# A change to a kernel

A Trainium2 kernel in raw Bass. Each change is traced through the code before it is run; then its result is given, and at the end why.

## The inputs

From the reference program:

~~~python
D_MODEL = 1024
BATCH = 1
SEQ = 512
DEPTH = 1
DEC_BATCH = 8
DEC_SEQ = 4
PAST_LEN = 256
PAGE_SIZE = 128
HEAD_DIM = 64
N_HEADS_FOX = 8
N_HEADS_DIL = 8
W_FOX = N_HEADS_FOX * HEAD_DIM
W_DIL = N_HEADS_DIL * HEAD_DIM
D_MIX = W_FOX + W_DIL
N_IN = 3 * W_FOX + 3 * W_DIL + N_HEADS_FOX
DIL_CONFIGS = ((128, 1), (512, 4), (2048, 16))
MAX_WINDOW = 2048
Q_BLOCK = 128
N_BUCKETS = 32
MAX_DISTANCE = 2048
N_KEYS = 128
N_EXPERTS = N_KEYS * N_KEYS
PEER_HEADS = 8
PEER_TOPK = 16
D_QUERY = 256
PEER_BLOCK = 256
RMS_EPS = 1e-6
FORGET_BIAS_INIT = 3.0
kernel_name = "hymba_fox_dilated_peer_step"
_drawn_inputs = setup_inputs
def setup_inputs(seed: int = 0) -> dict:
    key = jax.random.key(seed)
    ks = jax.random.split(key, 24)
    f32 = jnp.float32
    n_pages = PAST_LEN // PAGE_SIZE
    n_used = DEC_BATCH * n_pages
    n_pool = n_used + max(1, n_used // 4)
    win_buf = min(MAX_WINDOW, PAST_LEN)
    def nrm(k, shape, scale):
        return jax.random.normal(k, shape, f32) * scale
    return {
        "x_prompt": nrm(ks[0], (BATCH, SEQ, D_MODEL), 1.0),
        "x_sample": nrm(ks[1], (DEC_BATCH, DEC_SEQ, D_MODEL), 1.0),
        "cache_k_fox": nrm(ks[2], (DEPTH, n_pool, PAGE_SIZE, N_HEADS_FOX, HEAD_DIM), 1.0),
        "cache_v_fox": nrm(ks[3], (DEPTH, n_pool, PAGE_SIZE, N_HEADS_FOX, HEAD_DIM), 1.0),
        "cache_logf_fox": jax.nn.log_sigmoid(FORGET_BIAS_INIT + nrm(ks[4], (DEPTH, n_pool, PAGE_SIZE, N_HEADS_FOX), 1.0)),
        "cache_k_win": nrm(ks[5], (DEPTH, DEC_BATCH, win_buf, N_HEADS_DIL, HEAD_DIM), 1.0),
        "cache_v_win": nrm(ks[6], (DEPTH, DEC_BATCH, win_buf, N_HEADS_DIL, HEAD_DIM), 1.0),
        "page_table": jax.random.permutation(ks[7], n_pool)[:n_used].reshape(DEC_BATCH, n_pages).astype(jnp.int32),
        "g_attn": 1.0 + nrm(ks[8], (DEPTH, D_MODEL), 0.02),
        "w_in": nrm(ks[9], (DEPTH, D_MODEL, N_IN), D_MODEL ** -0.5),
        "b_fgate": FORGET_BIAS_INIT + nrm(ks[10], (DEPTH, N_HEADS_FOX), 0.1),
        "g_out_fox": 1.0 + nrm(ks[11], (DEPTH, W_FOX), 0.02),
        "g_out_dil": 1.0 + nrm(ks[12], (DEPTH, W_DIL), 0.02),
        "w_out": nrm(ks[13], (DEPTH, D_MIX, D_MODEL), D_MIX ** -0.5),
        "rel_bias": nrm(ks[14], (N_BUCKETS, N_HEADS_DIL), 0.5),
        "g_ffn": 1.0 + nrm(ks[15], (DEPTH, D_MODEL), 0.02),
        "w_query": nrm(ks[16], (DEPTH, D_MODEL, PEER_HEADS * D_QUERY), D_MODEL ** -0.5),
        "sub_keys": nrm(ks[17], (DEPTH, 2, N_KEYS, D_QUERY // 2), (D_QUERY // 2) ** -0.5),
        "u_experts": nrm(ks[18], (DEPTH, N_EXPERTS, D_MODEL), D_MODEL ** -0.5),
        "v_experts": nrm(ks[19], (DEPTH, N_EXPERTS, D_MODEL), (PEER_HEADS * PEER_TOPK) ** -0.5),
        "g_final": 1.0 + nrm(ks[20], (D_MODEL,), 0.02),
    }
def setup_inputs(seed=0):
    import zlib
    import numpy as np
    out = dict(_drawn_inputs(seed))
    spreads = {}
    factors = {'g_out_fox': 16.925, 'g_out_dil': 17.678, 'g_ffn': 30.288, 'g_final': 8.715}
    for name, (base, spread) in spreads.items():
        noise = np.random.default_rng([zlib.crc32(name.encode()), seed]).standard_normal(out[name].shape)
        drawn = base * np.exp(spread * noise) if base else spread * noise
        out[name] = jnp.asarray(drawn.astype(out[name].dtype))
    for name, factor in factors.items():
        out[name] = (out[name] * factor).astype(out[name].dtype)
    return out
~~~

## The kernel

This version passes the check below. Parts that the changes do not touch are left out, as marked.

~~~python
import math
import numpy as np
import concourse.bass as bass
from concourse import mybir
from contextlib import ExitStack
F32 = mybir.dt.float32
F32R = mybir.dt.float32r
U32 = mybir.dt.uint32
BF16 = mybir.dt.bfloat16
ACT = mybir.ActivationFunctionType
ALU = mybir.AluOpType
AX = mybir.AxisListType
P = 128
D = 1024
# ... lines 15 to 23 left out
PAIRS = NH
# ... lines 25 to 37 left out
NSLOT = NH * TOPK
SG = P // NS
SR = NSLOT // SG
ROW = SG + 1
def rows(t):
    return P if t < TT - 1 else NS
def build(nc, A, O):
# ... lines 45 to 48 left out
    def sb(stack, name, shape, dt=F32, side="left"):
        return stack.enter_context(nc.sbuf_tensor(name, shape, dt, side=side))
# ... lines 51 to 59 left out
    with ctx:
# ... lines 61 to 82 left out
        def pipelined_norm(sems, source, row_of, slot_tiles, gain, stat, root, rtmp, sq, tp, hi, lo):
# ... lines 84 to 98 left out
            def half_split_hi(act):
                for n in range(HALVES):
# ... lines 101 to 103 left out
                    nc.scalar.activation(hi[:, k0:k0 + 4, t * P:t * P + r], tp[n % 3][:, :, :r], ACT.Copy).then_inc(split_hi, 1)
# ... lines 105 to 172 left out
        def token_rows_product(st, tag, xhi, xlo, w, wld, w_dram, w_tiles, evacuate, acc):
# ... lines 174 to 181 left out
            def on_scalar(act, chunks=range(w_tiles)):
                for chunk in chunks:
# ... lines 184 to 186 left out
                    nc.scalar.activation(whi[:, chunk % 2], w[:, chunk % 2], ACT.Copy).then_inc(hi_done, 1)
# ... lines 188 to 215 left out
        qkT = sb(attn, "qkT", [P, 2 * PAIRS, NT])
# ... lines 217 to 310 left out
        with ExitStack() as st:
# ... lines 312 to 337 left out
            def project_on_scalar(act):
                act.sem_inc(ev_done, 2)
                act.wait_ge(f_ld, 32)
                nc.scalar.activation(wfhi[:], wf[:], ACT.Copy).then_inc(f_hi, 1)
                def split(m, u):
                    act.wait_ge(wld[u], 16 * m + 16)
                    act.wait_ge(mm_done, 2 * m + u + 1)
                    nc.scalar.activation(whi[:, u], w[:, u], ACT.Copy).then_inc(hi_done, 1)
                def turn(m, last):
                    split(m, 1)
                    act.wait_ge(mm_done, 2 * m + 3)
                    nc.scalar.activation(qkT[:, 2 * m, :].rearrange("p (a b) -> p a b", a=2),
                                         zp[0][:, :, :HALF], ACT.Copy).then_inc(ev_done, 1)
# ... lines 351 to 357 left out
                    nc.scalar.activation(kz[:].rearrange("p (a b) -> p a b", a=2),
                                         zp[1][:, :, :HALF], ACT.Copy).then_inc(ev_done, 1)
# ... lines 360 to 533 left out
        with ExitStack() as st:
# ... lines 535 to 556 left out
            FOX = PAIRS // 2
            def unit(j, i, u):
                return 8 * j + 2 * i + u
            def staged(j):
                return 16 * (j // 2 + 1 if j < FOX else FOX // 2 + 2 * (j // 2 + 1 - FOX // 2))
# ... lines 562 to 592 left out
            def attend_on_sync(sp):
# ... lines 594 to 596 left out
                def stage(j):
                    for u in range(2):
# ... lines 599 to 601 left out
                        if j < FOX:
# ... lines 603 to 605 left out
                        if j >= FOX + 2:
                            sp.wait_ge(biased, unit(j - 2 - FOX, QB - 1, u) + 1)
# ... lines 608 to 613 left out
                sp.wait_ge(v_multiplied, 4 * TT)
                sp.dma_start(pt[:], A["page_table"]).then_inc(sam["pt"], 16)
                sp.dma_start(gO[:], A["g_out"]).then_inc(gO_ld, 16)
                sp.wait_ge(tiles_done, 32)
                sp.wait_ge(k_out, 32 * NH)
                sp.wait_ge(v_kept, 5 * TT)
                for kind, (prompt_out, sample_out) in enumerate(((O["vfp"], O["vfs"]), (O["vwp"], O["vws"]))):
                    sp.dma_start(prompt_out.rearrange("(t p) n -> p t n", p=P),
                                 v[:, 0:TT - 1, kind * 512:(kind + 1) * 512]).then_inc(v_out, 16)
                    sp.dma_start(sample_out, v[:NS, TT - 1, kind * 512:(kind + 1) * 512]).then_inc(v_out, 16)
                for j in range(2, PAIRS):
                    stage(j)
                sp.wait_ge(v_out, 64)
            def attend_on_tensor(pe):
                pe.wait_ge(const_ev, 2)
                def scores(j, i):
                    n = (i + 1) * P
                    if j == 0 and i < 2:
                        pe.wait_ge(v_kept, 4 * TT + 2 * i + 2)
                    for u in range(2):
                        here = unit(j, i, u)
                        if here >= 4:
                            pe.wait_ge(max_done, here - 3)
                    for u in range(2):
                        ch = slice(u * HD, (u + 1) * HD)
                        last = nc.tensor.matmul(S[i % 2 * 2 + u][:, :n], qkT[ch, 2 * j, i * P:(i + 1) * P], qkT[ch, 2 * j + 1, :n],
                                                start=True, stop=j >= FOX, skip_group_check=True)
                        if j >= FOX:
                            last.then_inc(s_mm, 1)
                    if j < FOX:
                        for u in range(2):
                            nc.tensor.matmul(S[i % 2 * 2 + u][:, i * P:n], identr[:], causalr[:, 0], start=False, stop=True,
                                             skip_group_check=True).then_inc(s_mm, 1)
                def turned_scores(j, i):
                    n = SEQ - i * P
                    if j == 0 and i == 0:
                        pe.wait_ge(v_kept, 5 * TT)
                        pe.wait_ge(f_dve, 11)
                    for u in range(2):
                        if unit(j, i, u) >= 2:
                            pe.wait_ge(e_done, unit(j, i, u) - 1)
                    for u in range(2):
                        ch = slice(u * HD, (u + 1) * HD)
                        nc.tensor.matmul(ST[u][:, :n], qkT[ch, 2 * j + 1, i * P:(i + 1) * P], qkT[ch, 2 * j, i * P:SEQ],
                                         start=True, stop=False, skip_group_check=True)
                    if j < FOX:
                        for u in range(2):
                            nc.tensor.matmul(ST[u][:, :P], identr[:], causalr[:, 1], start=False, stop=False, skip_group_check=True)
                    if i == 0:
                        pe.wait_ge(diag_done, 2 * j + 2)
                    for u in range(2):
                        nc.tensor.matmul(ST[u][:, :n], onesr[:], diag[:, j % 2, u, i:], start=False, stop=True,
                                         skip_group_check=True).then_inc(t_mm, 1)
                def values(j, i):
                    pe.wait_ge(e_done, unit(j, i, 1) + 1)
                    if i == 0 and j == 0:
                        pe.wait_ge(kn_done, NH + 1)
                        pe.wait_ge(ones_set, 1)
                    if i == 0 and j:
                        pe.wait_ge(moved, j)
                    for u in range(2):
                        ch = slice(u * HD, (u + 1) * HD)
                        nc.tensor.matmul(OT[ch, i * P:], v[:, i, (2 * j + u) * HD:(2 * j + u + 1) * HD], ET[:, u, at[i]:at[i + 1]],
                                         start=i == 0, stop=i == QB - 1, skip_group_check=True)
                    for u in range(2):
                        ch = slice(u * HD, (u + 1) * HD)
                        last = nc.tensor.matmul(DN[ch, i * P:], ones[:, :HD], ET[:, u, at[i]:at[i + 1]],
                                                start=i == 0, stop=i == QB - 1, skip_group_check=True)
                    last.then_inc(pv_mm, 1)
                for i in range(QB):
# ... lines 684 to 692 stand in the diff
            def attend_on_vector(dve):
                nc.vector.memset(ones[:], 1.0).then_inc(ones_set, 1)
                def maxima(j, i):
                    n = (i + 1) * P
                    for u in range(2):
                        if i == 0:
                            dve.wait_ge(stg[j % 2 * 2 + u], staged(j))
                        dve.wait_ge(s_mm, unit(j, i, u) + 1)
                        bias = bt[:, j % 2, u, :n] if j < FOX else bt[:, j % 2, u, SEQ - n:]
                        nc.vector.tensor_tensor_reduce(
                            out=S[i % 2 * 2 + u][:, :n], in0=S[i % 2 * 2 + u][:, :n], in1=bias, scale=-1.0, scalar=3.0e38,
                            op0=ALU.add, op1=ALU.min, accum_out=negm[:, j % 2, u, i:i + 1]).then_inc(max_done, 1)
                def diagonals(j):
                    if j >= FOX:
                        return
                    for u in range(2):
                        dve.wait_ge(max_done, unit(j, QB - 1, u) + 1)
                        if j >= 2:
                            dve.wait_ge(t_mm, unit(j - 2, QB - 1, u) + 1)
                        nc.vector.tensor_tensor(diag[:, j % 2, u], ident[:].unsqueeze(1).broadcast_to([P, QB, P]),
                                                negm[:, j % 2, u].unsqueeze(2).broadcast_to([P, QB, P]), ALU.mult).then_inc(diag_done, 1)
                def add_bias(j, i):
                    n = SEQ - i * P
                    for u in range(2):
                        here = unit(j, i, u)
                        dve.wait_ge(t_mm, here + 1)
                        nc.vector.tensor_tensor(ST[u][:, :n], ST[u][:, :n], bT[:, j % 2, u, :n], ALU.add).then_inc(biased, 1)
                def invert(j, part):
                    cols = slice(part * SEQ // 2, (part + 1) * SEQ // 2)
                    dve.wait_ge(moved, j + 1)
                    nc.vector.reciprocal(on[:, j % 2, cols], on[:, j % 2, cols]).then_inc(inv, 1)
                def keep(j):
                    dve.wait_ge(inv, 2 * (j + 1))
                    nc.vector.tensor_tensor(on[:, j % 2], o_raw, on[:, j % 2], ALU.mult).then_inc(normed, 1)
                def split_lo(j):
                    dve.wait_ge(o_hi, j + 1)
                    nc.vector.scalar_tensor_tensor(mid_lo[:, j, :SEQ], on[:, j % 2], gO[:, j:j + 1], mid_hi[:, j, :SEQ].bitcast(F32),
                                                   ALU.mult, ALU.subtract).then_inc(o_lo, 1)
                    if j % 4:
                        if j % 4 > 1:
                            dve.wait_ge(summed, j // 4 * 3 + j % 4 - 1)
                        nc.vector.tensor_tensor(sqsum[:, j // 4], sqsum[:, j // 4], sqt, ALU.add).then_inc(summed, 1)
                for i in range(QB):
                    maxima(0, i)
# ... lines 737 to 746 stand in the diff
                            keep(j - 1)
                        if i == 3 and j:
                            split_lo(j - 1)
                    if j + 1 < PAIRS:
                        diagonals(j + 1)
                invert(PAIRS - 1, 0)
                invert(PAIRS - 1, 1)
                keep(PAIRS - 1)
                split_lo(PAIRS - 1)
            def attend_on_scalar(act):
                act.wait_ge(const_ld, 16)
                nc.scalar.activation(causalr[:].rearrange("p a b -> p (a b)"), causal, ACT.Copy)
                nc.scalar.activation(identr[:], ident[:], ACT.Copy).then_inc(const_ev, 1)
                def diagonal(j, i):
                    for u in range(2):
                        act.wait_ge(max_done, unit(j, i, u) + 1)
                        act.wait_ge(t_mm, unit(j - 2, QB - 1, u) + 1)
                        last = nc.scalar.activation(diag[:, j % 2, u, i], ident[:], ACT.Copy, scale=negm[:, j % 2, u, i:i + 1])
                        if i == QB - 1:
                            last.then_inc(diag_done, 1)
                def split_hi(j):
                    act.wait_ge(normed, j + 1)
                    if j == 0:
                        act.wait_ge(gO_ld, 16)
                        act.wait_ge(f_out, 48)
                    if j % 4 > 1 or j == 5:
                        act.wait_ge(summed, j // 4 * 3 + j % 4 - 1)
                    nc.scalar.activation(sqt if j % 4 else sqsum[:, j // 4], on[:, j % 2], ACT.Square)
                    nc.scalar.activation(mid_hi[:, j, :SEQ], on[:, j % 2], ACT.Copy, scale=gO[:, j:j + 1]).then_inc(o_hi, 1)
                def move(j):
                    act.wait_ge(pv_mm, QB * (j + 1))
                    if j:
                        act.wait_ge(normed, j)
                    if j >= 2:
                        act.wait_ge(o_lo, j - 1)
                    nc.scalar.activation(on[:, j % 2], DN[:], ACT.Copy)
                    nc.scalar.activation(o_raw, OT[:], ACT.Copy).then_inc(moved, 1)
                for j in range(PAIRS):
                    if j:
                        move(j - 1)
                    for i in range(QB):
                        n = SEQ - i * P
                        for u in range(2):
                            here = unit(j, i, u)
                            if j and u == 0:
                                act.wait_ge(pv_mm, QB * (j - 1) + i + 1)
                            if j < FOX:
                                act.wait_ge(t_mm, here + 1)
                                nc.scalar.activation(ET[:, u, at[i]:at[i + 1]], ST[u][:, :n], ACT.Exp, bias=cumT[:, i, 2 * j + u:2 * j + u + 1],
                                                     scale=1.0 / SCALE8).then_inc(e_done, 1)
                            else:
                                act.wait_ge(biased, here - 8 * FOX + 1)
                                nc.scalar.activation(ET[:, u, at[i]:at[i + 1]], ST[u][:, :n], ACT.Exp, scale=1.0 / SCALE8).then_inc(e_done, 1)
                        if j + 1 >= FOX and j + 1 < PAIRS:
                            diagonal(j + 1, i)
                        if i == 2 and j:
                            split_hi(j - 1)
                move(PAIRS - 1)
                split_hi(PAIRS - 1)
        vw = sb(persistent, "vw", [P, GT, D], side="right")
        w_out = vw[:].rearrange("p (u c) (k n) -> p u (c k) n", u=2, n=256)
        h_loaded = sem("h_loaded")
        w_out_loaded = [late_sem(f"w_out_ld{u}") for u in range(2)]
        with ExitStack() as st:
            qd[1] = sb(st, "qd1", [P, 4, DEC_B, NS])
            scan_ones = sb(st, "sones", [P, PAST + DEC_S])
            o_s = sb(st, "o_s", [NS, D])
            sq_s = sb(st, "sq_s", [NS, 512])
            full_s = sb(st, "full_s", [P, KD, NS])
            hmask = sb(st, "hmask", [P, NH])
# ... lines 817 to 832 left out
            def sample_on_gpsimd(pool):
                pool.wait_ge(moved, PAIRS)
# ... lines 835 to 838 left out
            def sample_on_sync(sp):
                sp.wait_ge(max_done, PAIRS * 2 * QB)
                sp.wait_ge(biased, (PAIRS - FOX) * 2 * QB)
                for u in range(2):
                    sp.dma_start(w_out[:, u], A["w_out"][u]).then_inc(w_out_loaded[u], 16)
                sp.wait_ge(moved, PAIRS)
# ... lines 845 to 904 left out
            def sample_on_scalar(act):
# ... lines 906 to 911 left out
                for kind in range(2):
                    act.wait_ge(s["os"], 2 * kind + 2)
                    nc.scalar.activation(o_s[:, kind * 512:(kind + 1) * 512], OS[kind][:], ACT.Copy).then_inc(s["oev"], 1)
# ... lines 915 to 921 left out
                nc.scalar.activation(mid_hi[:, :, SEQ:], full_s[:], ACT.Copy).then_inc(s["turn"], 1)
            def sample_on_tensor(pe):
                def scores(i):
                    kind, g = units[i]
                    if g == 0:
                        pe.wait_ge(s["qd"], 8 * (kind + 1))
                    if i >= 2:
                        pe.wait_ge(s["l"], i - 1)
                    for c in range(4):
                        nc.tensor.matmul(SS[i % 2][:, PAST:], qd[kind][:, c, GB * g:GB * (g + 1), :],
                                         qkT[:, 2 * (kind * 4 + c) + 1, SEQ:], start=c == 0, stop=c == 3)
                    for bi in range(GB):
                        b = GB * g + bi
                        pe.wait_ge((kld, kwin)[kind][g], 16 * GB * (NPG, 1)[kind])
                        for c in range(4):
                            last = nc.tensor.matmul(SS[i % 2][NS * bi:NS * (bi + 1), :PAST], qd[kind][:, c, b, :], kc[:, b, c, :],
                                                    start=c == 0, stop=c == 3)
                    last.then_inc(s["s_mm"], 1)
                def select(i):
                    kind, g = units[i]
                    pe.wait_ge(s["om"], i + 1)
                    if i == 0:
                        pe.wait_ge(moved, PAIRS)
                    nc.tensor.matmul(OS[kind][:], sel[:, g], Om[:, i % 2], start=g == 0, stop=g == 1).then_inc(s["os"], 1)
                pe.wait_ge(max_done, PAIRS * 2 * QB)
                scores(0)
# ... lines 948 to 953 left out
                for i, (kind, g) in enumerate(units):
                    if i + 1 < 4:
                        scores(i + 1)
# ... lines 957 to 1020 left out
        eidx = sb(tables, "eidx", [P, SR + LOOK, ROW], U32)
        sgate = sb(tables, "sgate", [P, SR, ROW])
        hid = sb(tables, "hid", [P, SR, ROW])
        coef = sb(tables, "coef", [P, SR, ROW])
        sample_idx = sb(tables, "sample_idx", [NS, NSLOT], U32)
        spread_idx = sb(tables, "spread_idx", [P, SR, 1], U32)
        spread_gate = sb(tables, "spread_gate", [P, SR, 1])
# ... lines 1028 to 1054 left out
        with ExitStack() as st:
# ... lines 1056 to 1090 left out
            def _(act):
                def split(chunk):
# ... lines 1093 to 1095 left out
                    nc.scalar.activation(whi[:, chunk % 2], w_out[:, chunk % 2], ACT.Copy).then_inc(hi_done, 1)
# ... lines 1097 to 1102 left out
                for u in range(2):
                    act.wait_ge(w_q_loaded[u], 16)
                    nc.scalar.activation(q_hi[:, u], w_q[:, u], ACT.Copy).then_inc(q_split, 1)
# ... lines 1106 to 1185 left out
        def u_split_hi(act, m, i, r):
            act.wait_ge(u_load[r], (m - r) * (16 // UR) + 16)
            act.wait_ge(h_mm, m + 1)
            nc.scalar.activation(uhi[:, i], uw[:, r], ACT.Copy).then_inc(u_hi, 1)
# ... lines 1190 to 1230 left out
        LAST_DOTS = SR * ROW - FIRST_DOTS - IN_TURNS
        TAIL = FIRST_DOTS + IN_TURNS
        assert PAIR_ROWS == LOOK and 0 < LAST_DOTS <= 3 * (GX - 3)
        names = ("tr", "trev", "cut", "oh", "dist", "first", "mm", "ev", "part", "x2p", "tab", "idx", "dot", "hrow", "act")
        gs = {n: sem("g_" + n) for n in names}
        u_table, v_table = A["u_rows"], A["v_experts"].rearrange("n p d -> (n p) d")
        def request(pool, n, pairs=0):
# ... lines 1238 to 1244 left out
            if n >= LOOK:
                pool.wait_ge(gs["dot"], n - LOOK + 1 + PAIR_ROWS * ROW * pairs)
# ... lines 1247 to 1251 left out
        def last_fetch(pool, t):
# ... lines 1253 to 1257 left out
            pool.wait_ge(gs["dot"], users[-1] + 1)
# ... lines 1259 to 1262 left out
        def multiply(dve, to, b, out):
            nc.vector.tensor_tensor_reduce(out=buffers[to], in0=buffers[to], in1=x2p[:, b // SG], scale=1.0, scalar=0.0,
                                           op0=ALU.mult, op1=ALU.add, accum_out=out).then_inc(gs["dot"], 1)
        with ExitStack() as st:
# ... lines 1267 to 1288 left out
            with ExitStack() as scores:
                zp = ps(scores, "qzp", [P, 2, SEQ])
                sp_ = ps(scores, "qsp", [P, 8, NK])
            gate = ExitStack()
            gp = [ps(gate, f"ggp{i}", [P, 4, P]) for i in range(2)]
            x2p = ps(gate, "x2p", [P, 2, D])
# ... lines 1295 to 1299 left out
            def route_on_sync(sp):
# ... lines 1301 to 1314 left out
                for g in range(SG):
                    cols = slice(g * SR, (g + 1) * SR)
                    sp.dma_start(spread_idx[NS * g:NS * (g + 1), :, 0], sample_idx[:, cols]).then_inc(table_spread, 16)
                sp.wait_ge(table_prep, 3)
                for g in range(SG):
                    cols = slice(g * SR, (g + 1) * SR)
# ... lines 1321 to 1348 left out
            def route_on_scalar(act):
# ... lines 1350 to 1355 left out
                def split(n, u, j):
                    act.wait_ge(wld[u], 16 * j + 16)
                    act.wait_ge(qs["mm"], n + 1)
                    nc.scalar.activation(whi[:, u], w[:, u], ACT.Copy).then_inc(qs["hi"], 1)
                def turn(j, last):
                    for u in range(2):
# ... lines 1362 to 1364 left out
                        nc.scalar.activation(qT[:, u].rearrange("p (a b) -> p a b", a=2), zp[:, :, :HALF],
                                             ACT.Copy).then_inc(qs["ev"], 1)
# ... lines 1367 to 1370 left out
                        nc.scalar.activation(sc[:, u, 0:TT - 1], sp_[:, 0:TT - 1], ACT.Copy)
                        nc.scalar.activation(sc[:NS, u, TT - 1], sp_[:NS, TT - 1], ACT.Copy).then_inc(qs["sev"], 1)
# ... lines 1373 to 1383 left out
                for e in range(QX):
# ... lines 1385 to 1387 left out
                    if e < 2:
                        act.wait_ge(qs["sev"], 2 * NH + 1)
                        act.wait_ge(x2r_spread, 16 * SG)
                        nc.scalar.activation(x2p[:, e], x2r[:, e], ACT.Copy).then_inc(gs["x2p"], 1)
# ... lines 1392 to 1394 left out
                    if e >= MIX:
                        act.wait_ge(gs["tr"], e - MIX + 1)
                        nc.scalar.activation(slotT[:, e - MIX], tp, ACT.Copy).then_inc(gs["trev"], 1)
# ... lines 1398 to 1434 left out
            def route_on_vector(dve):
                nc.vector.memset(sc[:], 0.0).then_inc(qs["clr"], 1)
                nc.vector.memset(eidx[:, SR:], 0)
# ... lines 1438 to 1514 left out
                nc.vector.scalar_tensor_tensor(eidx[:, 0:SR, 0:SG], I1[:, 0].rearrange("p (g k) -> p g k", k=SG), float(NK),
# ... lines 1516 to 1521 left out
                nc.vector.tensor_copy(eidx[:, 0:SR, SG:], spread_idx[:]).then_inc(gs["tab"], 1)
# ... lines 1523 to 1557 left out
        names = ("a", "ahi", "alo", "vhi", "vlo", "vmm", "clear", "idx", "crow", "s0", "s1", "fetched", "init")
        xs = {n: sem("x_" + n) for n in names}
# ... lines 1560 to 1564 left out
        def fetch_v_row(pool, r, slot, b):
            if b == 0:
                pool.wait_ge(xs["idx"], r + 1)
            pool.wait_ge(xs["fetched"], r * ROW + b + 1)
# ... lines 1569 to 1571 left out
        def weigh(dve, c, par):
            nc.vector.tensor_tensor(hd[par][:, c].rearrange("p (c t) -> p c t", c=NCH),
                                    hd[par][:, c].rearrange("p (c t) -> p c t", c=NCH), gt[par][:, :, c], ALU.mult).then_inc(xs["a"], 1)
        def round_v(act, c):
            nc.scalar.activation(vhi[:, c], vw[:, c], ACT.Copy).then_inc(xs["vhi"], 1)
        def rest_of_v(dve, m, c):
            dve.wait_ge(xs["vhi"], m + 1)
            nc.vector.tensor_tensor(vlo[:, c], vw[:, c], vhi[:, c].bitcast(F32), ALU.subtract).then_inc(xs["vlo"], 1)
        def round_a(act, m, c, par):
            act.wait_ge(xs["a"], m + 1)
            nc.scalar.activation(ahi[:, c], hd[par][:, c], ACT.Copy).then_inc(xs["ahi"], 1)
        def rest_of_a(dve, m, c, par):
            dve.wait_ge(xs["ahi"], m + 1)
            nc.vector.tensor_tensor(alo[:, c], hd[par][:, c], ahi[:, c].bitcast(F32), ALU.subtract).then_inc(xs["alo"], 1)
# ... lines 1586 to 1652 left out
        def gate_on_vector(dve):
# ... lines 1654 to 1669 left out
            def dot(n, out, pair=0):
# ... lines 1671 to 1676 left out
            def keep(pair, half, n):
                done = FIRST_DOTS // ROW + half * ROW
                dve.wait_ge(gs["dot"], (done + n + PAIR_ROWS * pair) * ROW)
# ... lines 1680 to 1684 left out
            def turn(pair, half, last):
# ... lines 1686 to 1688 left out
                for i in range(GTI):
# ... lines 1690 to 1696 left out
                    while at < rows_here * ROW * (i + 1) // GTI:
                        q, b = divmod(at, ROW)
                        dot(FIRST_DOTS + half * ROW * ROW + at, hrow[:, q, b:b + 1], pair)
# ... lines 1700 to 1703 left out
            split_lo(G0 + 1, 1, 1)
            for i in range(AHEAD):
                build_one_hots(0, i)
            for n in range(FIRST_DOTS):
                dot(n, hid[:, n // ROW, n % ROW:n % ROW + 1])
            over_turns(dve, turn)
            for e in range(GX - 2):
                split_lo(NK - GX + e + 2, e % 2, (e + 2) % UR)
                for t in range(3 * e, min(3 * e + 3, LAST_DOTS)):
                    row, b = divmod(TAIL + t, ROW)
                    to = tail_buffer(t)
                    landings = len([n for n in range(TAIL) if n % LOOK == to]) + t // ROW + 1
                    dve.wait_ge(gathered[to], 16 * landings)
                    multiply(dve, to, b, hid[:, row, b:b + 1])
                if e == GX - 4:
                    dve.wait_ge(gs["dot"], SR * ROW)
                    nc.vector.tensor_copy(idx_row[:, 0:BR], eidx[:, 0:BR]).then_inc(xs["idx"], BR)
                    dve.sem_inc(xs["fetched"], ROW)
                    dve.wait_ge(stored[1], 16 * (NI + 1))
                    for c in range(GT):
                        rest_of_v(dve, c, c)
            dve.wait_ge(gs["act"], 1)
            nc.vector.tensor_tensor(coef[:], hid[:], sgate[:], ALU.mult)
            dve.wait_ge(gld[0], 32)
            for c in range(GT):
                weigh(dve, c, 0)
            for c in range(GT):
                rest_of_a(dve, c, c, 0)
        def gate_on_scalar(act):
            act.sem_inc(stored[0], 16)
            act.sem_inc(stored[1], 16)
            act.sem_inc(gs["first"], GR // 2)
            u_split_hi(act, G0 + 1, 1, 1)
            def first_one_hot(j, i):
                u, r = groups[i]
                act.wait_ge(gs["cut"], 2 * j + u + 1)
                act.wait_ge(gs["mm"], j * N2 + i + 1)
                for k in range(4):
                    last = nc.scalar.activation(oh[:, i % RING, k], iota[:], ACT.Abs, scale=-1.0,
                                                bias=chunkT[:, u, 1, 4 * r + k:4 * r + k + 1])
                last.then_inc(gs["dist"], 1)
                act.wait_ge(gs["dist"], j * (N2 // 2) + i // 2 + 1)
                nc.scalar.activation(oh[:, i % RING], oh[:, i % RING], ACT.Relu, scale=-1.0, bias=1.0).then_inc(gs["first"], 1)
            first_one_hot(0, 1)
            def turn(pair, half, last):
                j = 2 * pair + half
                def tile(i, part):
                    m = G0 + GTI * j + i
                    if part == 1:
                        hidden_gelu(act, m, i % 2, False)
                        u_split_hi(act, m + 2, i % 2, slot(half, i + 2))
                def store(j, u):
                    act.wait_ge(gs["ev"], j * N2 + (u + 1) * GR + 2)
                    act.dma_start(gate_dram[2 * j + u], gst[:, u]).then_inc(stored[u], 16)
                def group(i):
                    u, r = groups[i]
                    if r == 1 and u == 1:
                        store(j, 0)
                    if r == 0:
                        act.wait_ge(stored[u], 16 * j + 16)
                    act.wait_ge(gs["mm"], j * N2 + i + RING + 1)
                    nc.scalar.activation(gst[:, u, :, 4 * r:4 * r + 4].rearrange("p i t -> p t i"), gp[i % 2][:],
                                         ACT.Copy).then_inc(gs["ev"], 1)
                    if i % 2 and i + 2 < N2:
                        first_one_hot(j, i + 2)
                    elif i % 2 and not (last and half):
                        first_one_hot(j + 1, i + 2 - N2)
                interleave(tile, group)
                store(j, 1)
            over_turns(act, turn)
            for e in range(GX):
                hidden_gelu(act, NK - GX + e, e % 2)
                if e < GX - 2:
                    u_split_hi(act, NK - GX + e + 2, e % 2, (e + 2) % UR)
                if 1 <= e <= GT:
                    act.wait_ge(stored[0], 16 * (NI + 1))
                    act.wait_ge(vld[e - 1], 16)
                    round_v(act, e - 1)
                if e == GX - 3:
# ... lines 1783 to 1788 stand in the diff
                        round_a(act, c, c, 0)
        def gate_on_sync(sp):
            def turn(pair, half, last):
                j = 2 * pair + half
                for i in range(GTI):
                    u_fetch(sp, G0 + GTI * j + i + UR, slot(half, i))
                    if i:
                        store_hidden(sp, G0 + GTI * j + i - 1, (i - 1) % 2)
                store_hidden(sp, G0 + GTI * j + GTI - 1, (GTI - 1) % 2)
            over_turns(sp, turn)
            for e in range(UR, GX):
                u_fetch(sp, NK - GX + e, e % UR)
                if e == UR + 1:
                    sp.wait_ge(gs["dot"], TAIL)
                    for i in range(GT):
                        sp.dma_start(vw[:, i], A["v_experts"][i]).then_inc(vld[i], 16)
            for u in range(2):
                sp.wait_ge(stored[u], 16 * (NI + 1))
            for i in range(2):
                sp.wait_ge(ge_stored[i], 8 * 2 * GT + 16)
            sp.wait_ge(gs["cut"], 2 * NI)
            load_gates(sp, 0, 0)
            for i in range(GT):
                sp.wait_ge(xs["vlo"], i + 1)
                sp.dma_start(vw[:, i], A["v_experts"][GT + i]).then_inc(vld[i], 16)
            sp.wait_ge(u_lo, NK + 2)
            load_gates(sp, 1, 1)
        gate.close()
        hidden.close()
        with ExitStack() as st:
            va = {t: ps(st, f"va{t}", [P, 2, SEQ]) for t in (1, 0, 2)}
            acc0 = ps(st, "acc0", [P, D])
            BT = 16
            NB = NK // BT
            assert BR * NB == SR
            def over_bodies(eng, step):
                step(0, True, False)
                with eng.Fori(0, NB - 2) as j:
                    step(j + 1, False, False)
                step(NB - 1, False, True)
            ns = {n: sem("n_" + n) for n in ("ld", "set", "tile", "sample", "first", "sum", "sq", "mean", "root", "inv", "y", "chain", "out", "gain", "y0")}
            ssq, root, rtmp = (sb(st, "f" + n, [P, TT]) for n in ("ssq", "root", "rtmp"))
            gf = sb(st, "fgain", [P, D])
            sq = sb(st, "fsq", [P, D])
            steps = ((0, TT - 2), (TT - 2, TT - 1), (TT - 1, TT))
            def sum_samples(pe):
                pe.wait_ge(x2r_spread, 16 * SG)
                pe.wait_ge(ns["first"], 1)
                pe.wait_ge(xs["s1"], SR + 1)
                for f in range(2):
                    ins = nc.tensor.matmul(acc0[:NS, f * SEQ:(f + 1) * SEQ], slot_sum[:], acc_s[:, f * SEQ:(f + 1) * SEQ], start=True, stop=True)
                ins.then_inc(ns["sample"], 1)
            def final_on_vector(dve):
                def add(t, source):
                    nc.vector.tensor_tensor(h[:rows(t), t], h[:rows(t), t], source, ALU.add).then_inc(ns["sum"], 1)
                def mean(g):
                    a, b = steps[g]
                    dve.wait_ge(ns["sq"], b)
                    nc.vector.tensor_scalar(ssq[:, a:b], ssq[:, a:b], 1.0 / D, EPS, ALU.mult, ALU.add).then_inc(ns["mean"], 1)
                def invert(g):
                    a, b = steps[g]
                    dve.wait_ge(ns["root"], g + 2)
                    rsqrt_refined(dve, ssq[:, a:b], root[:, a:b], rtmp[:, a:b], ns["chain"], 4 * g).then_inc(ns["inv"], 1)
                def scale(t, g):
                    r = rows(t)
                    dve.wait_ge(ns["inv"], g + 1)
                    nc.vector.scalar_tensor_tensor(h[:r, t], h[:r, t], ssq[:r, t:t + 1], gf[:r], ALU.mult, ALU.mult).then_inc(ns["y"], 1)
                dve.wait_ge(ns["ld"], 16)
                dve.wait_ge(ns["sq"], 1)
                nc.vector.tensor_tensor(h[:, 0], h[:, 0], gf[:], ALU.mult).then_inc(ns["gain"], 1)
                for t in range(TDT):
                    dve.wait_ge(ns["tile"], t + 1)
                    add(t + 1, va[t][:].rearrange("p a b -> p (a b)"))
                mean(0)
                invert(0)
                scale(1, 0)
                mean(1)
                dve.wait_ge(ns["sample"], 1)
                add(TT - 1, acc0[:NS])
                invert(1)
                scale(3, 1)
                mean(2)
                scale(2, 0)
                invert(2)
                scale(4, 2)
            def final_on_scalar(act):
                def square(t):
                    if t:
                        act.wait_ge(ns["sum"], t)
                        act.wait_ge(ns["sq"], t)
                    nc.scalar.activation(sq[:rows(t)], h[:rows(t), t], ACT.Square, accum_out=ssq[:rows(t), t:t + 1]).then_inc(ns["sq"], 1)
                def square_root(g):
                    a, b = steps[g]
                    act.wait_ge(ns["mean"], g + 1)
                    nc.scalar.activation(root[:, a:b], ssq[:, a:b], ACT.Sqrt).then_inc(ns["root"], 1)
                act.wait_ge(xs["s0"], SR * SG + 1)
                nc.scalar.activation(h[:, 0], acc0[:], ACT.Copy).then_inc(ns["first"], 1)
                act.wait_ge(ns["set"], 1)
                nc.scalar.activation(root[:], ssq[:], ACT.Sqrt).then_inc(ns["root"], 1)
                act.wait_ge(ns["first"], 1)
                act.wait_ge(ns["root"], 1)
                square(0)
                square(1)
                square(2)
                square_root(0)
                square(3)
                square_root(1)
                act.wait_ge(ns["gain"], 1)
                act.wait_ge(ns["inv"], 1)
                nc.scalar.activation(h[:, 0], h[:, 0], ACT.Copy, scale=ssq[:, 0:1]).then_inc(ns["y0"], 1)
                square(4)
                square_root(2)
            def final_on_sync(sp):
                for t, ready, n in ((1, "y", 1), (0, "y0", 1), (3, "y", 2), (2, "y", 3), (4, "y", 4)):
                    sp.wait_ge(ns[ready], n)
                    to = O["y_sample"] if t == TT - 1 else O["y_prompt"][t * P:(t + 1) * P]
                    sp.dma_start(to, h[:rows(t), t]).then_inc(ns["out"], 16)
                sp.wait_ge(ns["out"], 16 * TT)
            def value_on_sync(sp):
                def body(b, first, last):
                    for q in range(BT // GT):
                        g = b * (BT // GT) + q
                        if not (first and q < 2):
                            sp.wait_ge(xs["alo"], (g - 1) * GT)
                            load_gates(sp, g, q % 2)
                        if not (first and q < 2):
                            for i in range(GT):
                                sp.wait_ge(xs["vlo"], (g - 1) * GT + i + 1)
                                sp.dma_start(vw[:, i], A["v_experts"][g * GT + i]).then_inc(vld[i], 16)
                for i in range(2):
                    sp.wait_ge(ge_stored[i], 8 * NK + 16)
# ... lines 1920 to 1927 stand in the diff
                        c = i % GT
                        if first and i < GT:
                            continue
                        act.wait_ge(vld[c], 4 * (m - c) + 16)
                        act.wait_ge(xs["vmm"], m - GT + 1)
                        round_v(act, c)
                        round_a(act, m, c, i // GT % 2)
                over_bodies(act, body)
            def value_on_vector(dve):
                nc.vector.memset(ssq[:], 1.0).then_inc(ns["set"], 1)
                dve.wait_ge(xs["init"], 1)
                dve.sem_inc(xs["s0"], 1)
                dve.wait_ge(xs["clear"], 1)
                dve.sem_inc(xs["s1"], 1)
                def add_expert(b, n):
                    q, c = divmod(n, ROW)
                    r = b * BR + q
                    dve.wait_ge(row_landed[c], 16 * r + 16)
                    if c < SG:
                        dve.wait_ge(xs["s0"], r * SG + c + 1)
                        nc.vector.scalar_tensor_tensor(acc0[:], gb[:, c], crow[:, q, c:c + 1], acc0[:],
                                                       ALU.mult, ALU.add).then_inc(xs["s0"], 1)
                        dve.wait_ge(xs["s0"], r * SG + c + 2)
                        dve.sem_inc(xs["fetched"], 1)
                    else:
                        nc.vector.scalar_tensor_tensor(acc_s[:], gb[:, c], crow[:, q, c:c + 1], acc_s[:],
                                                       ALU.mult, ALU.add).then_inc(xs["s1"], 1)
                        dve.wait_ge(xs["s1"], r + 2)
                        dve.sem_inc(xs["fetched"], 1)
                        nc.vector.tensor_copy(idx_row[:, q:q + 1], eidx[:, bass.ds(r + BR, 1)]).then_inc(xs["idx"], 1)
                def body(b, first, last):
                    nc.vector.tensor_copy(crow[:], coef[:, bass.ds(b * BR, BR)]).then_inc(xs["crow"], 1)
                    dve.wait_ge(xs["crow"], b + 1)
                    at = 0
                    for i in range(BT):
                        m = b * BT + i
                        c = i % GT
                        par = i // GT % 2
                        ready = first and i < GT
                        if c == 0 and not ready:
                            dve.wait_ge(gld[par], 16 * (b * (BT // GT) + i // GT - par) + 32)
                        if not ready:
                            weigh(dve, c, par)
                            rest_of_v(dve, m, c)
                        while at < BR * ROW * (i + 1) // BT:
                            add_expert(b, at)
                            at += 1
                        if not ready:
                            rest_of_a(dve, m, c, par)
                over_bodies(dve, body)
            def value_on_gpsimd(pool):
                pool.wait_ge(gs["mm"], NI * N2 + RING)
                nc.gpsimd.memset(acc_s[:], 0.0).then_inc(xs["clear"], 1)
                def body(b, first, last):
                    at = 0
                    for i in range(BT):
                        while at < BR * ROW * (i + 1) // BT:
                            q, k = divmod(at, ROW)
                            if not (last and q == BR - 1):
                                fetch_v_row(pool, b * BR + q + 1, (q + 1) % BR, k)
                            at += 1
                over_bodies(pool, body)
            def value_on_tensor(pe):
                def body(b, first, last):
                    for i in range(BT):
                        m = b * BT + i
                        c = i % GT
                        pe.wait_ge(xs["vlo"], m + 1)
                        pe.wait_ge(xs["alo"], m + 1)
                        start, stop = first and i == 0, last and i == BT - 1
                        for t in range(TDT):
# ... lines 1999 to 2003 left out
                            if start and t == 2:
                                pe.wait_ge(gs["dot"], SR * ROW)
# ... lines 2006 to 2011 left out
                        if not stop:
                            ins.then_inc(xs["vmm"], 1)
# ... lines 2014 to 2135 left out
~~~

## The check

Each version is built for the chip and then run in the instruction-level simulator with its race detector on. The run must end, and the outputs must be finite and agree with the reference within bounds. A version can fail by a data race, a semaphore race, a deadlock, NaN or inf, wrong values, a read of memory that it has not written, or a refusal by the build. The simulator fills memory that was never written with NaN and refuses most reads of bytes that still belong to an earlier tile.

## Change 1, to the kernel above

~~~diff
--- before.py
+++ after.py
@@ -684,9 +684,11 @@
                     scores(0, i)
                 for j in range(PAIRS):
                     for i in range(QB):
-                        if j + 1 < PAIRS:
+                        if j + 1 < PAIRS and j < FOX:
                             scores(j + 1, i)
                         turned_scores(j, i)
+                        if j + 1 < PAIRS and j >= FOX:
+                            scores(j + 1, i)
                         if i:
                             values(j, i - 1)
                     values(j, QB - 1)
@@ -737,10 +739,10 @@
                 diagonals(0)
                 for j in range(PAIRS):
                     for i in range(QB):
+                        if j >= FOX:
+                            add_bias(j, i)
                         if j + 1 < PAIRS:
                             maxima(j + 1, i)
-                        if j >= FOX:
-                            add_bias(j, i)
                         if i < 2 and j:
                             invert(j - 1, i)
                         if i == 1 and j:
@@ -1783,6 +1785,7 @@
                     act.wait_ge(gs["dot"], SR * ROW)
                     act.wait_ge(gs["hrow"], NI)
                     nc.scalar.activation(hid[:], hid[:], ACT.Gelu).then_inc(gs["act"], 1)
+                    nc.scalar.activation(acc0[:], h[:, 0], ACT.Copy).then_inc(xs["init"], 1)
                 if e == GX - 2:
                     act.wait_ge(gs["mm"], NI * N2 + RING)
                     for c in range(GT):
@@ -1920,8 +1923,6 @@
                 sp.dma_start(gf[:], A["g_final"].broadcast_to([P, D])).then_inc(ns["ld"], 16)
                 over_bodies(sp, body)
             def value_on_scalar(act):
-                act.wait_ge(gs["dot"], SR * ROW)
-                nc.scalar.activation(acc0[:], h[:, 0], ACT.Copy).then_inc(xs["init"], 1)
                 def body(b, first, last):
                     for i in range(BT):
                         m = b * BT + i
~~~

### Trace

1. Hunks in order.
   - Hunk 1 (`attend_on_tensor`): for j >= FOX, `scores(j + 1, i)` moves behind `turned_scores(j, i)`. It touches S, ST, `s_mm`, `t_mm`.
   - Hunk 2 (`attend_on_vector`): for j >= FOX, `add_bias(j, i)` moves ahead of `maxima(j + 1, i)`. It touches ST, S, negm, `biased`, `max_done`.
   - Hunk 3 (`gate_on_scalar`): adds the copy of `h[:, 0]` into `acc0` with `xs["init"]` at e == GX-3.
   - Hunk 4 (`value_on_scalar`): removes that copy and its wait on `gs["dot"]`.

2. Hunk 1, first changed trip j=4, i=0 (FOX=4, QB=4, PAIRS=8). `turned_scores(4,0)` waits `e_done` >= 31 and 32, which are exps of pair 3, and `diag_done` >= 10. Could diag of pair 4 now depend on something behind it? ACT's `diagonal(4, i)` runs in its j=3 trip and needs `max_done` up to unit(4,3,1)+1 = 40. Those maxima and `scores(4, ·)` belong to the j=3 trips, whose order is unchanged. Its `t_mm` wait is for pair 2. No cycle.

3. Then DVE runs `add_bias(4,0)`, waiting `t_mm` >= 33 and 34, which PE has just issued. PE goes to `scores(5,0)` with `max_done` >= 37 and 38, already met in pair 4. DVE `maxima(5,0)` waits `s_mm` >= 41 and 42. Both queues now use the order turned, scores.

4. Middle trip j=5, i=2. `turned_scores` units 44, 45 wait `e_done` >= 43, 44, the exps of (5,1). ACT reaches them after `diagonal(6,0)`, which needs `max_done` >= 49 and 50; `scores(6,0)` precedes on PE. `values(5,1)` waits `e_done` >= 44, also behind nothing later. Last trips: j=6, i=3 issues `scores(7,3)`; j=7 issues none, and neither does DVE, so the final 64 maxima still complete for the sample part.

5. Does any reused buffer lose its order? S is reused four units on and guarded by `here - 3`. ST is reused two units on: DVE bias, then exp after `biased`, then PE after `e_done`. `maxima(j+1)` overwrites negm of j-1: its `s_mm` follows PE's `turned_scores(j-1,0)`, which waited for that diag. ACT's `diagonal(j+1)` overwrites diag only after `t_mm` of unit(j-1, 3, u). ET reuse has `pv_mm`. All hold.

6. `add_bias(j, i)` reads `bT` with no staging wait of its own. `maxima(j, 0)`, a trip earlier on the same DVE queue, waits `stg` >= `staged(j)`. The full count means landed data, as the Trainium skill says on DMA semaphores. `stage(6)` waits for `biased` 7 and 8, from `add_bias(4,3)`; this now comes earlier. Part of `stage` is left out, but its awaited counts need no later maxima.

7. Remaining DVE neighbours: `invert(j-1,0)` waits `moved`, produced by ACT at the head of trip j after `pv_mm` 4j. `keep` follows two inverts at i=1; `split_lo` at i=3 follows ACT's `split_hi` at i=2, which needs ACT's diagonal at i=2, hence `maxima(j+1,2)`, an earlier DVE item. No loop.

8. Hunk 3: is `acc0` bound when `gate_on_scalar` is called? The lines from the end of `gate_on_sync` through `gate.close()` to `acc0 = ps(...)` are all printed and contain no call, so the call can only come after binding.

9. Which banks does `acc0` lie on? gp takes 1+1 banks and x2p 8 KiB, 4 banks, leaving at most two for `hidden`. va1, va0, va2 take six, acc0 two. PE's t == 2 start and the old copy both wait `gs["dot"]` >= SR*ROW, consistent with va2 and acc0 on x2p. The allocation lines for `hidden` are left out.

10. Does the early copy meet a live x2p read? Just ahead stands `act.wait_ge(gs["dot"], SR * ROW)`, kept for the Gelu. Each `multiply` increments `dot` on completion, so all x2p reads are over. The two later `hidden_gelu` calls use `hidden`, not these banks under step 9. The output is fp32, legal for ScalarE into PSUM per the Trainium skill's PSUM page.

11. `xs["init"]` still gets one increment; `value_on_vector` waits for 1 before its `s0` chain. The removed dot wait is met earlier on the same queue. `h[:, 0]` is next written in the final part by ACT after `s0` completes. The left-out lines show no printed writer between.

12. Forecast: no fault found. The riskiest access is the early write of `acc0` over x2p's banks; `act.wait_ge(gs["dot"], SR * ROW)` closes it, with the left-out `hidden` layout as the residue.

Verdict before the run: it passes the check (chance of passing: 88 in 100).

### Result

The version passed the check.

## Why change 1 passed

A near version failed with a data race:

~~~text
PsumBankConflict: PSUM bank conflict (core 0): Activation WRITE(acc0) and the earlier DVE READ(x2p) both use PSUM bank 6, partitions 0-31, and nothing orders them: the earlier instruction is DVE instruction #2173 and engine Activation is only synchronized with DVE instructions through #2163.
[cut]
~~~

From that version to this one:

~~~diff
--- before.py
+++ after.py
@@ -1776,6 +1776,4 @@
             for e in range(GX):
                 hidden_gelu(act, NK - GX + e, e % 2)
-                if e == 0:
-                    nc.scalar.activation(acc0[:], h[:, 0], ACT.Copy).then_inc(xs["init"], 1)
                 if e < GX - 2:
                     u_split_hi(act, NK - GX + e + 2, e % 2, (e + 2) % UR)
@@ -1788,4 +1786,5 @@
                     act.wait_ge(gs["hrow"], NI)
                     nc.scalar.activation(hid[:], hid[:], ACT.Gelu).then_inc(gs["act"], 1)
+                    nc.scalar.activation(acc0[:], h[:, 0], ACT.Copy).then_inc(xs["init"], 1)
                 if e == GX - 2:
                     act.wait_ge(gs["mm"], NI * N2 + RING)
~~~

The easiest place to break is the copy `nc.scalar.activation(acc0[:], h[:, 0], ACT.Copy)`, because `acc0` reuses PSUM that `x2p` held, and `multiply` reads `x2p[:, b // SG]` on the Vector engine. In this version the copy sits in `if e == GX - 3:`, behind `act.wait_ge(gs["dot"], SR * ROW)` on the same queue. `multiply` increments `gs["dot"]` when it completes, so the wait orders the copy after the dots.

The near version put the same copy under `if e == 0:`, before that wait. Its message names Activation WRITE(acc0) against DVE READ(x2p) in bank 6, partitions 0-31. Activation was synchronized with DVE only through #2163, while the read was #2173. The diff moves only this copy, and the `gs["dot"]` wait now ahead of it orders the copy after all the dots.

The deciding rule is in the message and in the Trainium skill's PSUM page: two engines on one bank and quadrant must be ordered. The page adds that the chip raises an error instead of stalling.

The reordering in the attention part leaves every wait inside its helper, and the traced waits are all met by earlier items; PE and DVE change together. For j >= FOX, PE issues `turned_scores(j, i)` then `scores(j + 1, i)`, and DVE runs `add_bias(j, i)` then `maxima(j + 1, i)`.

The trace in hindsight. The forecast was right. Step 10 decided it, by placing `act.wait_ge(gs["dot"], SR * ROW)` ahead of the new copy. The recounted waits agree: `e_done` 31 and 32, `diag_done` 10, `max_done` 37 and 38, `s_mm` 41 and 42, `biased` 7 and 8. Step 9 inferred the bank layout, since the allocation of `hidden` is left out; the near version's message confirms that `acc0` shares bank 6 with `x2p`. Step 10 speaks of `multiply`; the body of `dot`, which serves the earlier dots, is left out, so that part rested on the name. Steps 6 and 11 also leaned on left-out lines. The pass settles those doubts for the simulator only.

To carry over. When a write into reused PSUM moves earlier onto another engine's program, check that the wait for the last read of the earlier tenant stands before it on that queue, as the `gs["dot"]` wait does here.
